# A change to a kernel

A Trainium2 kernel in raw Bass. Each change is traced through the code before it is run; then its result is given, and at the end why.

## The inputs

From the reference program:

~~~python
D_MODEL = 1024
BATCH = 1
SEQ = 256
DEPTH = 2
N_META = 16
D_MIX = D_MODEL
POOL_WIDTH = D_MIX // 4
POOL_WINDOWS = (2, 4, 8, 16)
POOL_GROUP = POOL_WIDTH // len(POOL_WINDOWS)
CONV_WIDTH = D_MIX // 4
CONV_K = 3
GLA_WIDTH = D_MIX // 2
GLA_HEADS = 4
GLA_DV = GLA_WIDTH // GLA_HEADS
GLA_DK = GLA_DV // 2
GLA_KW = GLA_HEADS * GLA_DK
GLA_GATE_RANK = 16
GLA_TAU = 16.0
GLA_CHUNK = 64
D_FF = 2816
FFN_RESID = 0.5
EPS = 1e-6
PROJ_SIZES = (POOL_WIDTH, CONV_WIDTH, CONV_WIDTH, CONV_WIDTH, GLA_KW, GLA_KW, GLA_WIDTH, GLA_GATE_RANK, GLA_WIDTH)
D_PROJ = sum(PROJ_SIZES)
kernel_name = 'hymba_pool_conv_gla_macaron_block'
_drawn_inputs = setup_inputs
def setup_inputs(seed: int = 0) -> dict:
    key = jax.random.key(seed)
    ks = jax.random.split(key, 22)
    f32 = jnp.float32
    nrm = lambda k, shape, s: jax.random.normal(k, shape, f32) * s
    gain = lambda k, shape: 1.0 + 0.02 * jax.random.normal(k, shape, f32)
    return {
        'x': nrm(ks[0], (BATCH, SEQ, D_MODEL), 1.0),
        'meta': nrm(ks[1], (N_META, D_MODEL), 1.0),
        'ffn1_pre': gain(ks[2], (DEPTH, D_MODEL)),
        'ffn1_post': gain(ks[3], (DEPTH, D_MODEL)),
        'ffn1_wg': nrm(ks[4], (DEPTH, D_MODEL, D_FF), D_MODEL ** -0.5),
        'ffn1_wu': nrm(ks[5], (DEPTH, D_MODEL, D_FF), D_MODEL ** -0.5),
        'ffn1_wd': nrm(ks[6], (DEPTH, D_FF, D_MODEL), D_FF ** -0.5),
        'mix_pre': gain(ks[7], (DEPTH, D_MODEL)),
        'mix_post': gain(ks[8], (DEPTH, D_MODEL)),
        'w_in': nrm(ks[9], (DEPTH, D_MODEL, D_PROJ), D_MODEL ** -0.5),
        'pool_w': nrm(ks[10], (DEPTH, len(POOL_WINDOWS), POOL_GROUP, POOL_GROUP), POOL_GROUP ** -0.5),
        'pool_scale': gain(ks[11], (DEPTH, POOL_WIDTH)),
        'conv_w': nrm(ks[12], (DEPTH, CONV_K, CONV_WIDTH), CONV_K ** -0.5),
        'gla_w2': nrm(ks[13], (DEPTH, GLA_GATE_RANK, GLA_KW), GLA_GATE_RANK ** -0.5),
        'gla_b2': nrm(ks[14], (DEPTH, GLA_KW), 0.01),
        'gla_norm': gain(ks[15], (DEPTH, GLA_WIDTH)),
        'w_out': nrm(ks[16], (DEPTH, D_MIX, D_MODEL), D_MIX ** -0.5),
        'ffn2_pre': gain(ks[17], (DEPTH, D_MODEL)),
        'ffn2_post': gain(ks[18], (DEPTH, D_MODEL)),
        'ffn2_wg': nrm(ks[19], (DEPTH, D_MODEL, D_FF), D_MODEL ** -0.5),
        'ffn2_wu': nrm(ks[20], (DEPTH, D_MODEL, D_FF), D_MODEL ** -0.5),
        'ffn2_wd': nrm(ks[21], (DEPTH, D_FF, D_MODEL), D_FF ** -0.5),
    }
def setup_inputs(seed=0):
    import zlib
    import numpy as np
    out = dict(_drawn_inputs(seed))
    spreads = {}
    factors = {'ffn1_post': 3.232,
     'mix_post': 2.691,
     'pool_scale': 12.181,
     'gla_b2': 8.0,
     'gla_norm': 13.593,
     'ffn2_pre': 4.072,
     'ffn2_post': 16.417}
    for name, (base, spread) in spreads.items():
        noise = np.random.default_rng([zlib.crc32(name.encode()), seed]).standard_normal(out[name].shape)
        drawn = base * np.exp(spread * noise) if base else spread * noise
        out[name] = __import__('jax').numpy.asarray(drawn.astype(out[name].dtype))
    for name, factor in factors.items():
        out[name] = (out[name] * factor).astype(out[name].dtype)
    return out
~~~

## The kernel

This version passes the check below. Parts that the changes do not touch are left out, as marked.

~~~python
from contextlib import ExitStack
import numpy as np
import concourse.bass as bass
from concourse import mybir
ALU = mybir.AluOpType
ACT = mybir.ActivationFunctionType
F32 = mybir.dt.float32
F32R = mybir.dt.float32r
I32 = mybir.dt.int32
U32 = mybir.dt.uint32
P = 128
NMETA = 16
D = 1024
KT = D // P
# ... lines 15 to 19 left out
RING = 4
UNIT = 2048
DOWN_K = (6, 6, 5, 5)
LAST_K = (4, 4, 4, 4, 4, 2)
# ... lines 24 to 30 stand in the diff
OUT = {name: n + 1 for n, name in enumerate(("q", "k", "pool", "cb", "cc", "cu", "g0", "g1"))}
EVACS = len(OUT)
POOL_WINDOWS = (2, 4, 8, 16)
# ... lines 34 to 38 left out
def shape_constants(T):
# ... lines 40 to 42 left out
    for g, w in enumerate(POOL_WINDOWS):
        at = P + (g // 2) * T
        c[(g % 2) * 64:(g % 2) * 64 + 64, at:at + T] = 1.0 / np.minimum(t + 1, w)
    s, t = np.arange(P)[:, None] % 32, np.arange(32)[None, :]
    at = P + 2 * T
# ... lines 48 to 52 left out
def trunk(nc, x, meta, ffn1_pre, ffn1_post, ffn1_wg, ffn1_wu, ffn1_wd, mix_pre, mix_post, w_in,
# ... lines 54 to 56 left out
    T = SEQ + NMETA
    DEPTH = w_in.shape[0]
    TAIL = T - 2 * P
    FFN_UNITS = 2 * GROUPS + 4 * len(DOWN_K)
    phases = []
    u0 = 0
    for layer in range(DEPTH):
        for kind in ("ffn1", "mix", "ffn2"):
            last = layer == DEPTH - 1
            phases.append(dict(
                kind=kind, layer=layer, u0=u0, b=len(phases),
                f=2 * layer + (kind == "ffn2"),
                m=layer,
                t_in=NMETA if last and kind == "ffn2" else 0,
                t_out=NMETA if last and kind != "ffn1" else 0))
            u0 += MIX_UNITS if kind == "mix" else FFN_UNITS
    NB = len(phases)
    def weights(ph):
        wg, wu, wd = (ffn1_wg, ffn1_wu, ffn1_wd) if ph["kind"] == "ffn1" else (ffn2_wg, ffn2_wu, ffn2_wd)
        tiled = lambda w: w[ph["layer"]].rearrange("(k p) n -> p k n", p=P)
        return tiled(wg), tiled(wu), tiled(wd)
    ctx = ExitStack()
    with ctx:
        def sb(name, shape, dt=F32):
            return ctx.enter_context(nc.sbuf_tensor(name, shape, dt))
        def sem(name):
            return ctx.enter_context(nc.semaphore(name))
        h = sb("h", [P, KT, T])
        x_hi = sb("x_hi", [P, KT, T], F32R)
        x_lo = sb("x_lo", [P, KT, T], F32R)
# ... lines 87 to 90 left out
        raw = sb("raw", [P, RING, UNIT])
        w_hi = sb("w_hi", [P, RING, UNIT], F32R)
        w_lo = sb("w_lo", [P, RING, UNIT], F32R)
        cst = sb("cst", [P, P + 2 * T + MASKED * 32])
        w_glow = sb("w_glow", [P, DEPTH * KT, NMETA])
# ... lines 96 to 101 stand in the diff
        wp = sb("wp", [P, DEPTH, 2, P])
        ident = cst[:, 0:P]
        inv_count = cst[:, P:P + 2 * T].rearrange("p (a t) -> p a t", a=2)
        r_mem = nc.dram_tensor("r_mem", [2 * DEPTH, 4, T // 4], F32, kind="Internal").ap()
        o_mem = nc.dram_tensor("o_mem", [DEPTH, HEADS, T], F32, kind="Internal").ap()
        sq_odd = sb("sq_odd", [P, 2, T])
        mean4 = sb("mean4", [P, T // 4])
        root4 = sb("root4", [P, T // 4])
# ... lines 110 to 112 left out
        def mask(n, rows, cols):
            at = P + 2 * T + n * 32
# ... lines 115 to 120 left out
        arena_at = nc.sbuf_base - arena_bytes
        laid = [0]
        def place(name, shape, dt=F32):
            n = 4 * int(np.prod(shape[1:]))
            t = nc.alloc_sbuf_tensor_at(name, shape, dt, offset=arena_at + laid[0])
            laid[0] += n
            assert laid[0] <= arena_bytes, (name, laid[0], arena_bytes)
            return t
# ... lines 129 to 135 stand in the diff
        par_rows = sq_odd[:, 0, 0:P]
        laid[0] = 0
        q = place("q", [P, 2, T])
# ... lines 139 to 169 left out
        ps = ctx.enter_context(nc.psum_tensor("ps", [P, 8, 512], F32))
        raw_in = [sem(f"raw_in{i}") for i in range(RING)]
        unit_hi = sem("unit_hi")
        unit_lo = sem("unit_lo")
        unit_used = sem("unit_used")
# ... lines 175 to 192 left out
        h_ready = sem("h_ready")
        xh_ready = sem("xh_ready")
        xl_ready = sem("xl_ready")
# ... lines 196 to 201 left out
        r_pre_in = sem("r_pre_in")
        o_stored = sem("o_stored")
        r_pre_out = sem("r_pre_out")
# ... lines 205 to 210 stand in the diff
        silu_done = sem("silu_done")
        up_evac = sem("up_evac")
        hid_mul = sem("hid_mul")
        hid_hi_ready = sem("hid_hi_ready")
        hid_lo_ready = sem("hid_lo_ready")
        pair_out = sem("pair_out")
# ... lines 217 to 266 left out
        C = {}
# ... lines 268 to 276 left out
        def col(name, layer, i):
            base, per = C[name]
            c = base + layer * per + i
            return par[:, c:c + 1]
        def load_rows(eng, name, src, per, landed):
# ... lines 282 to 286 left out
            eng.dma_start(par_rows[r0:r0 + DEPTH * per, :], by_tile).then_inc(landed, 16)
        def f32(ap):
            return ap.bitcast(F32)
        def quarters(x_, t0):
            return x_[:, t0:T].rearrange("p (j t) -> p j t", j=4)
        def squares(blk, pair):
            if phases[blk]["kind"] == "mix":
                return sq_odd if pair % 2 else dec[:, pair // 2]
            return sq_all[:, 2 * pair:2 * pair + 2]
        def spread(ph_t0, n):
# ... lines 297 to 302 stand in the diff
        def proj_from(ph, name):
            if name in ("q", "cb", "g0", "g1"):
                return ph["t_out"]
            return max(ph["t_out"] - 2, 0) if name in ("cc", "cu") else 0
# ... lines 307 to 309 left out
        def _(sp):
            def load(slot, value, *copies):
                sp.wait_ge(unit_lo, value)
                for dst, src in copies:
                    sp.dma_start(dst, src).then_inc(raw_in[slot], 16)
            def first_unit():
                wg, wu, _ = weights(phases[0])
                dst = raw[:, 0].rearrange("p (s k n) -> p s k n", s=2, k=4)
                sp.dma_start(meta_tok[:, :], meta).then_inc(meta_in, 16)
                for half in range(2):
# ... lines 320 to 322 left out
                    if half:
                        sp.dma_start(dst[:, 0, ks], wg[:, ks, 0:256]).then_inc(raw_in[0], 16)
                    sp.dma_start(dst[:, 1, ks], wu[:, ks, 0:256]).then_inc(raw_in[0] if half else first_up_in, 16)
# ... lines 326 to 340 left out
            for ph in phases:
# ... lines 342 to 384 left out
                else:
                    wi = w_in[layer].rearrange("(k p) n -> p k n", p=P)
                    wo = w_out[layer].rearrange("(k p) n -> p k n", p=P)
                    def block_unit(j, w, k0, nk, c0, n):
                        slot = (u0 + j) % RING
                        dst = raw[:, slot, 0:nk * n].rearrange("p (k n) -> p k n", k=nk)
# ... lines 391 to 405 left out
        def _(act):
# ... lines 407 to 415 left out
            load_table(ACT.Copy)
            def high(slot, n, arrived, free):
                act.wait_ge(raw_in[slot], arrived)
                act.wait_ge(unit_used, free)
                act.activation(w_hi[:, slot, 0:n], raw[:, slot, 0:n], ACT.Copy).then_inc(unit_hi, 1)
# ... lines 421 to 428 stand in the diff
            def pair_evac(blk, pair, bank, t0, sem_, count):
                src = ps[:, bank:bank + 2, 0:T - t0]
                mix = phases[blk]["kind"] == "mix"
                if pair < 3:
                    act.wait_ge(sem_, count)
                    dst = squares(blk, pair)
                    act.activation(dst[:, :, t0:T], src, ACT.Square).then_inc(sq_pair, 1)
                    act.activation(f[:, 2 * pair:2 * pair + 2, t0:T], src, ACT.Copy).then_inc(pair_out, 1)
                else:
                    if mix:
                        act.wait_ge(sq_used, phases[blk]["m"] + 1)
                    dst = squares(blk, 3)
                    act.wait_ge(tile_done, blk + 1)
# ... lines 442 to 447 stand in the diff
            def first_high():
                tiles = lambda w: w[:, 0].rearrange("p (s n) -> p s n", s=2)[:, :, 512:1024]
                act.wait_ge(raw_in[0], 32)
                act.activation(tiles(w_hi), tiles(raw), ACT.Copy).then_inc(unit_hi, 1)
# ... lines 452 to 471 left out
            for ph in phases:
                u0, layer, bnd, t0 = ph["u0"], ph["layer"], ph["b"], ph["t_in"]
                if bnd:
                    split_h(bnd, {"ffn1": "ffn1_pre", "mix": "mix_pre", "ffn2": "ffn2_pre"}[ph["kind"]], layer, t0)
                w4 = (T - t0) // 4
                act.wait_ge(ss_pre, bnd + 1)
                act.activation(mean4[:, 0:w4], ps[:, 4, 0:w4], ACT.Sqrt, bias=eps[:, :],
                               scale=1.0 / D).then_inc(pre_root, 1)
# ... lines 480 to 491 left out
                if ph["kind"] != "mix":
                    fi = ph["f"]
                    def group(parity, ua, i4, i32, idx, dst, first=False):
# ... lines 495 to 497 left out
                        act.wait_ge(gate_ready, idx)
# ... lines 499 to 502 left out
                        act.activation(dst, up[:, parity, :, t0:T], ACT.Copy).then_inc(hid_hi_ready, 1)
# ... lines 504 to 518 left out
                    for pair in range(KT // 2):
# ... lines 520 to 522 left out
                        for j in range(4):
                            u = d0 + 4 * pair + j + RING
                            if not last_pair:
# ... lines 526 to 531 stand in the diff
                    def ahead(j):
                        high_unit(u0 + j, UNIT)
                    def decays(j):
                        act.wait_ge(dec_arg, JOBS * m + j + 1)
                        n = T if j < TAILED or j == JOBS - 1 else 2 * P
                        if j == 0:
                            act.activation(inv_dec[:, :, :], dec[:, 0], ACT.Exp, scale=-1.0 / TAU).then_inc(inv_exp, 1)
# ... lines 539 to 541 left out
                    def scores_out(j):
                        act.wait_ge(job_mm, JOBS * m + j + 1)
                        bank = job_bank(j)
                        if j < JOBS - 2:
                            bs = 2 * BASE << (j - 1)
                            hf = bs // 2
                            for o in range(0, P, bs):
                                src = ps[o:o + hf, bank:bank + 2, 0:4 * hf].rearrange("p r (g t) -> p r g t", g=4)
                                dst = s_all[o:o + hf, :, :, o + hf:o + bs].rearrange("p c (a r) t -> p r (c a) t", r=2)
# ... lines 551 to 555 left out
                        else:
                            for c, at in ((0, 2 * P), (1, P)):
                                src = ps[:, bank:bank + 2, 2 * TAIL * c:2 * TAIL * (c + 1)]
# ... lines 559 to 626 left out
                    for n in range(2):
# ... lines 628 to 630 left out
                        if n == 0:
                            act.wait_ge(o_inv, m + 1)
                            act.dma_start(o_mem[m, :, t1:T], la[0:P:32, 1, t1:T]).then_inc(o_stored, 16)
# ... lines 634 to 637 left out
                    for a in range(4):
                        act.wait_ge(y_ready, 6 * m + a + 3)
                        high_y(x_hi[:, 4 + a, t1:T], y_head[:, a, t1:T])
                    ahead(13)
                    ahead(14)
                    load_table(ACT.Sqrt)
# ... lines 644 to 649 stand in the diff
                t_end = ph["t_out"] if ph["kind"] == "mix" else t0
                act.wait_ge(ss_post, bnd + 1)
                w4 = (T - t_end) // 4
                act.activation(mean4[:, 0:w4], ps[:, 3, 0:w4], ACT.Sqrt, bias=eps[:, :],
                               scale=1.0 / D).then_inc(post_root, 1)
        @block.vector
        def _(v_):
            own = [0]
            def mark(ins):
                ins.then_inc(dve, 1)
                own[0] += 1
                return own[0]
            def low(slot, n, count):
                v_.wait_ge(unit_hi, count)
                v_.tensor_tensor(w_lo[:, slot, 0:n], raw[:, slot, 0:n], f32(w_hi[:, slot, 0:n]), ALU.subtract)\
                  .then_inc(unit_lo, 1)
            def low_unit(u, n):
                low(u % RING, n, u + 1)
# ... lines 668 to 704 stand in the diff
                v_.reciprocal(root4[:, 0:w4], mean4[:, 0:w4]).then_inc(done, 1)
            def last_rows(u0):
                d0 = u0 + UP_UNITS
# ... lines 708 to 716 left out
                v_.wait_ge(unit_used, d0 + len(LAST_K) + RING)
# ... lines 718 to 722 left out
                for tt in range(2):
# ... lines 724 to 728 left out
                    v_.scalar_tensor_tensor(last_ms[:, tt, 0:1], moments[:, tt, 0:1], moments[:, tt, 0:1],
                                            moments[:, tt, 1:2], ALU.mult, ALU.add).then_inc(tok_ms, 1)
# ... lines 731 to 756 left out
            def first_low():
                tiles = lambda w: w[:, 0].rearrange("p (s n) -> p s n", s=2)[:, :, 512:1024]
                v_.wait_ge(unit_hi, 1)
                v_.tensor_tensor(tiles(w_lo), tiles(raw), f32(tiles(w_hi)), ALU.subtract).then_inc(unit_lo, 1)
# ... lines 761 to 766 left out
            v_.tensor_copy(par[:, 0:n_first], ps[:, 2, 0:n_first]).then_inc(par_ready, 1)
            v_.wait_ge(meta_tr, 1)
            v_.tensor_copy(h[:, :, 0:NMETA], ps[:, 3, 0:KT * NMETA].rearrange("p (k t) -> p k t", k=KT)).then_inc(meta_h, 1)
            def low_x(kk):
                v_.wait_ge(xh_ready, kk + 1)
                v_.scalar_tensor_tensor(x_lo[:, kk, :], h[:, kk, :], col("ffn1_pre", 0, kk),
                                        f32(x_hi[:, kk, :]), ALU.mult, ALU.subtract).then_inc(xl_ready, 1)
            def first_h(kk):
                v_.wait_ge(ends_tr, kk + 2)
                v_.tensor_copy(h[:, kk, NMETA:T], ps[:, 4 + kk % 4, 0:2 * P]).then_inc(h_ready, 1)
# ... lines 777 to 783 left out
            for kk in range(4):
                low_x(kk)
            for kk in range(4, KT):
                first_h(kk)
            low_unit(1, UNIT)
            for kk in range(4, KT):
# ... lines 790 to 797 stand in the diff
                if ph["kind"] != "mix":
# ... lines 799 to 811 stand in the diff
                    group(0, u0 + RING, 0, GROUPS * fi + 1, first=True)
                    with v_.Fori(0, GROUPS // 2) as i:
                        for g in (1, 2):
# ... lines 815 to 819 left out
                    for pair in range(KT // 2):
                        last_pair = pair == KT // 2 - 1
                        for j in range(4):
                            u = d0 + 4 * pair + j + RING
                            if not last_pair:
# ... lines 825 to 832 stand in the diff
                                             par[:, c0:c0 + DEPTH * KT].unsqueeze(2).to_broadcast([P, DEPTH * KT, NMETA]),
                                             ALU.mult).then_inc(glow_ready, 1)
                    t_end = t0
                else:
                    m, t_end = ph["m"], ph["t_out"]
                    t1, tz = t_end, proj_from(ph, "cc")
                    def ahead(j):
                        low_unit(u0 + j, UNIT)
# ... lines 841 to 876 left out
                    def k_decay(j):
# ... lines 878 to 882 left out
                        v_.tensor_tensor(keys(kd[:, j % 2]), keys(k), keys(d), ALU.mult).then_inc(k_dec, 1)
                    def take_scores(j):
                        v_.wait_ge(job_mm, JOBS * m + j + 1)
                        bank = job_bank(j)
                        src = ps[:, bank:bank + 2, 0:P].rearrange("p r (g t) -> p r g t", g=4)
# ... lines 888 to 896 left out
                    def low_y(n, kk, src):
                        v_.wait_ge(y_hi, 8 * m + n)
                        hi, lo = (yq_hi, yq_lo) if kk < 4 else (x_hi, x_lo)
                        v_.tensor_tensor(lo[:, kk, t1:T], src, f32(hi[:, kk, t1:T]), ALU.subtract).then_inc(y_lo, 1)
                    def out_of_psum(name, dst, bank, used, by=r_pre):
                        ta = proj_from(ph, name)
                        v_.wait_ge(unit_used, last_of(ph, used))
# ... lines 904 to 906 left out
                    for a in range(2):
                        w4 = T // 4
                        last = v_.tensor_scalar(la[:, a, :].rearrange("p (j t) -> p j t", j=4),
                                                ps[:, 4:8, a * w4:(a + 1) * w4], col("gla_b2", layer, a),
# ... lines 911 to 917 stand in the diff
                    v_.wait_ge(lt_step, 3 * m + 3)
                    flat = lambda x_: x_[:, :, :].rearrange("p a t -> p (a t)")
                    c = mark(v_.scalar_tensor_tensor(flat(la), flat(la), 0.0, flat(lt), ALU.min, ALU.subtract))
# ... lines 921 to 972 left out
                    for a in range(2):
                        v_.wait_ge(dve, c - 1 + a)
                        v_.tensor_tensor(c_cu[:, a, t1:T], c_cu[:, a, t1:T], c_b[:, a, t1:T], ALU.mult).then_inc(y_ready, 1)
# ... lines 976 to 981 left out
                    v_.reciprocal(la[:, 1, t1:T], la[:, 0, t1:T]).then_inc(o_inv, 1)
# ... lines 983 to 993 left out
                    for a in range(4):
                        v_.tensor_tensor(y_head[:, a, t1:T], y_head[:, a, t1:T], o_inverse[:, a, t1:T], ALU.mult)\
                          .then_inc(y_ready, 1)
# ... lines 997 to 1004 stand in the diff
                last.then_inc(pair_out, 1)
                invert(post_root, bnd + 1, post_inv, t_end)
                nx = phases[bnd + 1]
                new_h(bnd + 1, POST[ph["kind"]], PRE[nx["kind"]], layer, nx["layer"], t_end)
        @block.gpsimd
        def _(pool):
# ... lines 1011 to 1013 left out
            def add_squares(blk, pairs, t0):
                acc = squares(blk, 0)
                for pair in range(1, pairs):
                    pool.wait_ge(sq_pair, 5 * blk + pair + 1)
                    ins = pool.tensor_tensor(acc[:, :, t0:T], acc[:, :, t0:T], squares(blk, pair)[:, :, t0:T], ALU.add)
                    ins.then_inc(sq_step, 1)
# ... lines 1020 to 1023 left out
                pool.tensor_tensor(acc[:, 0, t0:T], acc[:, 0, t0:T], acc[:, 1, t0:T], ALU.add).then_inc(sq_acc, 1)
            step_ = [0]
            def add_h_squares(bnd, t0):
# ... lines 1027 to 1032 stand in the diff
                pool.wait_ge(sq_half, 2 * bnd)
                add(0, 2, 8).then_inc(sq_sum, 1)
                add(4, 5, 8).then_inc(sq_sum, 1)
                add(6, 7, 8).then_inc(sq_sum, 1)
            for ph in phases:
# ... lines 1038 to 1040 left out
                if ph["kind"] != "mix":
                    fi = ph["f"]
                    def group(parity, idx, dst_hi, dst_lo):
                        pool.wait_ge(silu_done, idx)
                        pool.wait_ge(up_evac, idx + 2)
                        pool.tensor_tensor(up[:, parity, :, t0:T], gate[:, parity, :, t0:T],
                                           up[:, parity, :, t0:T], ALU.mult).then_inc(hid_mul, 1)
# ... lines 1048 to 1117 left out
        def _(pe):
            def mm3(out_, wh, wl, xh, xl, first, last):
                pe.matmul(out_, wh, xh, start=first, stop=False)
                pe.matmul(out_, wh, xl, start=False, stop=False)
                return pe.matmul(out_, wl, xh, start=False, stop=last)
            def unit(slot, count, view, k_list, m_list, bank, xs, t0, k_first, k_last, high=None, low=None,
# ... lines 1124 to 1133 left out
                for n, ms_ in enumerate(m_sets):
                    for kk, kg in enumerate(k_list):
# ... lines 1136 to 1138 left out
                        if high:
                            pe.wait_ge(*high(kg))
# ... lines 1141 to 1155 left out
                last.then_inc(unit_used, 1)
            def up_view(slot):
                def view(w, kk, mm):
                    tiles = w[:, slot].rearrange("p (s k n) -> p s k n", s=2, k=4)
                    return tiles[:, mm // 2, kk, (mm % 2) * P:(mm % 2 + 1) * P]
                return view
            def k_view(slot, nk, n):
                def view(w, kk, mm):
                    return w[:, slot, 0:nk * n].rearrange("p (k n) -> p k n", k=nk)[:, kk, mm * P:(mm + 1) * P]
                return view
            def add_tile(bank, src, t0, first, last):
                w4 = (T - t0) // 4
                for j in range(4):
# ... lines 1169 to 1178 stand in the diff
                pe.wait_ge(sq_acc, blk + 1)
                if phases[blk]["kind"] == "mix":
                    pe.wait_ge(pair_out, 4 * blk + 2)
                add_tile(3, squares(blk, 0)[:, 0], t0, True, False)
                if phases[blk]["kind"] == "mix":
# ... lines 1184 to 1186 left out
            def sum_tile(blk, t0, n):
                pe.wait_ge(sq_pair, 5 * blk + 4 + n)
                last = add_tile(3, squares(blk, 3)[:, n], t0, False, n == 1)
                if n == 1:
                    last.then_inc(ss_post, 1)
            def opening(ph, view_of, t0):
                u0, bnd = ph["u0"], ph["b"]
                def first_token(mm):
                    return ph["t_out"] if ph["kind"] == "mix" and mm < 2 else t0
                def spread_pre():
                    pe.wait_ge(glow_out, ph["m"] + 1)
                    spread_roots(t0, pre_bc)
                def decay_gate():
                    pe.wait_ge(r_pre_out, ph["m"] + 1)
                    pe.wait_ge(mix_in, 96)
                    w4 = T // 4
                    for a in range(2):
                        for j in range(4):
                            rows_ = slice(32 * j, 32 * j + NMETA)
                            last = pe.matmul(ps[:, 4 + j, a * w4:(a + 1) * w4], w2[rows_, ph["layer"], a * P:(a + 1) * P],
                                             glow[rows_, :], start=True, stop=True)
                    last.then_inc(z_mm, 1)
                def with_low(j):
# ... lines 1210 to 1225 stand in the diff
                        for kk in k_list:
                            kg = 4 * j + kk
                            pe.wait_ge(xh_ready, kg + 1)
                            for mm in range(4):
# ... lines 1230 to 1240 left out
                    pe.wait_ge(unit_lo, 1 + RING)
                    products(w_lo, 0, (2, 3))
                    with_low(0)
                    pe.wait_ge(unit_hi, 2)
                    products(w_hi, 1, range(4))
                    pe.wait_ge(unit_lo, 2 + RING)
# ... lines 1247 to 1268 stand in the diff
                        last = add_tile(4, f[:, kk], t0, kk == 0, kk == KT - 1)
                last.then_inc(ss_pre, 1)
                if ph["kind"] == "mix":
                    pe.wait_ge(glow_ready, 1)
                    w4 = T // 4
                    for kk in range(KT):
                        for j in range(4):
                            last = pe.matmul(ps[32 * j:32 * j + NMETA, 5, 0:w4], w_glow[:, ph["layer"] * KT + kk, :],
# ... lines 1277 to 1286 stand in the diff
                    nk, k0 = LAST_K[j], sum(LAST_K[:j])
                    o = ps[:, 4 + 2 * half + tt, :]
                    rows_ = slice(NMETA + tt * P, NMETA + (tt + 1) * P)
                    w = lambda w_, kk: w_[:, u % RING, kk * 512:(kk + 1) * 512]
                    pe.wait_ge(unit_lo, u + 1 + RING)
                    for kk in range(nk):
                        kg = k0 + kk
                        if half == 0 and tt == 0:
                            pe.wait_ge(*hid_tile(kg))
# ... lines 1296 to 1305 left out
                for half in range(2):
                    for j in range(n if half == 0 else n - 2):
                        products(half, j, 0)
                        products(half, j, 1).then_inc(unit_used, 1)
# ... lines 1310 to 1318 left out
            def stay_warm(bank, products):
                for _ in range(products):
                    pe.matmul(ps[:, bank, 0:T], ones[:, 0:P], ones[:, :], start=True, stop=True)
# ... lines 1322 to 1345 left out
            for ph in phases:
                u0, layer, bnd, t0 = ph["u0"], ph["layer"], ph["b"], ph["t_in"]
                xs = (x_hi, x_lo)
                if ph["kind"] != "mix":
# ... lines 1350 to 1370 left out
                    for pair in range(KT // 2):
# ... lines 1372 to 1375 left out
                        if pair >= 2:
                            pe.wait_ge(pair_out, 4 * bnd + pair - 1)
                        k0 = 0
                        for j, nk in enumerate(DOWN_K):
# ... lines 1380 to 1383 left out
                            if pair == 3 and j == 3:
                                kw = dict(m_sets=[[0], [1]], after=[tile_done])
                            unit(u % RING, u + 1 + RING, k_view(u % RING, nk, 256), range(k0, k0 + nk), range(2),
                                 4 + 2 * (pair % 2), hid, t0, 0, FT - 1, **kw)
# ... lines 1388 to 1394 stand in the diff
                    t_end = t1
                    names = [n_ for n_, _ in PROJ]
                    def part(name, bank, k0, k1):
                        u = u0 + 2 + names.index(name)
                        view = k_view(u % RING, 8, 256)
                        ta = proj_from(ph, name)
                        if k0 == 0:
                            pe.wait_ge(unit_lo, u + 1 + RING)
# ... lines 1403 to 1406 left out
                        if k1 == KT:
                            last.then_inc(unit_used, 1)
# ... lines 1409 to 1414 left out
                    def job(j):
                        bank = job_bank(j)
# ... lines 1417 to 1520 left out
                    y_waits = dict(high=lambda kg: (y_hi, 8 * m + kg + 1), low=lambda kg: (y_lo, 8 * m + kg + 1))
# ... lines 1522 to 1524 left out
                    pe.wait_ge(og_done, m + 1)
                    out_unit(12, 4)
# ... lines 1527 to 1540 stand in the diff
def kernel(**inputs):
    import concourse.bacc as bacc
    from concourse.bass_utils import run_bass_kernel_spmd
# ... lines 1544 to 1552 left out
~~~

## The check

Each version is built for the chip and then run in the instruction-level simulator with its race detector on. The run must end, and the outputs must be finite and agree with the reference within bounds. A version can fail by a data race, a semaphore race, a deadlock, NaN or inf, wrong values, a read of memory that it has not written, or a refusal by the build. The simulator fills memory that was never written with NaN and refuses most reads of bytes that still belong to an earlier tile.

## Change 1, to the kernel above

~~~diff
--- before.py
+++ after.py
@@ -24,7 +24,9 @@
 LOG_DECAY_MIN = -50.0
 MIX_UNITS = 14
 TAU = 16.0
-WARM_START, WARM_BOUNDARY = 4, 3
+WARM_START = 4
+ORDER = (0, 1, 4, 5, 6, 7, 2, 3)
+AHEAD = (2, 3)
 C_QK = 1024
 C_GLOW = 2048
 PROJ = (("v0", 1536), ("v1", 1792), ("pool", 0), ("cb", 256), ("cc", 512), ("cu", 768), ("g0", 2064), ("g1", 2320))
@@ -96,6 +98,8 @@
         ones = sb("ones", [P, T])
         par = sb("par", [P, P])
         r_pre = sb("r_pre", [P, T])
+        r_post = sb("r_post", [P, T])
+        both_gains = sb("both_gains", [P, len(AHEAD) * (3 * DEPTH - 1)])
         eps = sb("eps", [P, 1])
         tables = sb("tables", [P, 32])
         w2 = sb("w2", [P, DEPTH, 256])
@@ -129,7 +133,9 @@
         hid_hi = place("hid_hi", [P, FT, T], F32R)
         hid_lo = place("hid_lo", [P, FT, T], F32R)
         gate = place("gate", [P, 2, 2, T])
+        low_at = arena_at + laid[0]
         up = place("up", [P, 2, 2, T])
+        up_lo = nc.alloc_sbuf_tensor_at("up_lo", [P, 4, T], F32R, offset=low_at)
         laid[0] = 0
         x_tok = place("x_tok", [P, 2, D])
         meta_tok = place("meta_tok", [NMETA, D])
@@ -205,6 +211,14 @@
         post_root = sem("post_root")
         post_inv = sem("post_inv")
         post_bc = sem("post_bc")
+        post_scaled = sem("post_scaled")
+        r_post_out = sem("r_post_out")
+        gains_ready = sem("gains_ready")
+        old_hi = sem("old_hi")
+        old_lo = sem("old_lo")
+        old_mm = sem("old_mm")
+        out_mm = sem("out_mm")
+        out_scaled = sem("out_scaled")
         eps_set = sem("eps_set")
         dve = sem("dve")
         gate_ready = sem("gate_ready")
@@ -297,6 +311,15 @@
             w = (T - ph_t0) // 4
             src = ps[:, 4:8, 0:w]
             return src if n == 1 else src.unsqueeze(1).to_broadcast([P, n, 4, w])
+        def lows(ph):
+            return x_lo if ph["kind"] == "mix" else up_lo
+        def spread_post(ph_t0):
+            return ps[:, 2:6, 0:(T - ph_t0) // 4]
+        POST = {"ffn1": "ffn1_post", "mix": "mix_post", "ffn2": "ffn2_post"}
+        PRE = {"ffn1": "ffn1_pre", "mix": "mix_pre", "ffn2": "ffn2_pre"}
+        def both(bnd, n):
+            c = len(AHEAD) * bnd + n
+            return both_gains[:, c:c + 1]
         def last_of(ph, what):
             return ph["u0"] + what + 1 + RING
         UP_UNITS = 2 * GROUPS
@@ -421,8 +444,14 @@
             def high_unit(u, n):
                 high(u % RING, n, 32 * (u // RING + 1), u + 1)
             def split_h(bnd, gain, layer, t0):
-                for kk in range(KT):
-                    act.wait_ge(h_ready, 8 * bnd + kk + 1)
+                act.wait_ge(post_scaled, bnd)
+                act.activation(quarters(r_post, t0), spread_post(t0), ACT.Copy).then_inc(r_post_out, 1)
+                for n, kk in enumerate(ORDER):
+                    act.wait_ge(h_ready, 8 * bnd + n + 1)
+                    if n == 0:
+                        act.wait_ge(old_mm, bnd)
+                    if kk == AHEAD[0]:
+                        act.wait_ge(out_mm, bnd)
                     act.activation(x_hi[:, kk, t0:T], h[:, kk, t0:T], ACT.Copy,
                                    scale=col(gain, layer, kk)).then_inc(xh_ready, 1)
                     act.activation(f[:, kk, t0:T], h[:, kk, t0:T], ACT.Square).then_inc(sq_ready, 1)
@@ -442,6 +471,16 @@
                     act.activation(dst[:, 0, t0:T], src[:, 0], ACT.Square).then_inc(sq_pair, 1)
                     act.wait_ge(sem_, count)
                     act.activation(dst[:, 1, t0:T], src[:, 1], ACT.Square).then_inc(sq_pair, 1)
+            def high_ahead(ph, t0):
+                nx = phases[ph["b"] + 1]
+                act.wait_ge(gains_ready, 1)
+                for n, kk in enumerate(AHEAD):
+                    act.activation(x_hi[:, n, t0:T], h[:, kk, t0:T], ACT.Copy,
+                                   scale=col(PRE[nx["kind"]], nx["layer"], kk)).then_inc(old_hi, 1)
+                act.wait_ge(pair_out, 4 * ph["b"] + 2)
+                for n, kk in enumerate(AHEAD):
+                    act.activation(x_hi[:, 2 + n, t0:T], f[:, kk, t0:T], ACT.Copy,
+                                   scale=both(ph["b"], n)).then_inc(old_hi, 1)
             def high_x(kk):
                 act.wait_ge(h_ready, kk + 1)
                 act.activation(x_hi[:, kk, :], h[:, kk, :], ACT.Copy, scale=col("ffn1_pre", 0, kk)).then_inc(xh_ready, 1)
@@ -526,6 +565,8 @@
                                 high_unit(u, DOWN_K[j] * 256)
                             elif j < 3 and bnd < NB - 1:
                                 high_unit(u, UNIT)
+                        if pair == 2:
+                            high_ahead(ph, t0)
                         pair_evac(bnd, pair, 4 + 2 * (pair % 2), t0, unit_used, last_of(ph, UP_UNITS + 4 * pair + 3))
                 else:
                     m, t1 = ph["m"], ph["t_out"]
@@ -644,6 +685,7 @@
                     ahead(15)
                     for pair in range(2):
                         pair_evac(bnd, pair, 2 * pair, t1, unit_used, last_of(ph, 11))
+                    high_ahead(ph, t1)
                     ahead(16)
                     pair_evac(bnd, 2, 4, t1, half_done, m + 1)
                     pair_evac(bnd, 3, 6, t1, unit_used, last_of(ph, 13))
@@ -668,37 +710,62 @@
             def tok(r, a, t0):
                 return r[:, t0:T].unsqueeze(1).to_broadcast([P, a, T - t0])
             def new_h(bnd, post, pre, layer, layer_pre, t0):
-                def low_x(kk):
-                    v_.wait_ge(xh_ready, 8 * bnd + kk + 1)
+                def low_x(n):
+                    kk = ORDER[n]
+                    v_.wait_ge(xh_ready, 8 * bnd + n + 1)
                     v_.scalar_tensor_tensor(x_lo[:, kk, t0:T], h[:, kk, t0:T], col(pre, layer_pre, kk),
                                             f32(x_hi[:, kk, t0:T]), ALU.mult, ALU.subtract).then_inc(xl_ready, 1)
                 c = {}
-                def scale(kk, n):
-                    v_.wait_ge(pair_out, 4 * (bnd - 1) + kk // 2 + 1)
-                    fq = f[:, kk, t0:T].rearrange("p (j t) -> p j t", j=4) if n == 1 else \
-                        f[:, kk:kk + 2, t0:T].rearrange("p k (j t) -> p k j t", j=4)
-                    c[kk] = c[kk + n - 1] = mark(v_.tensor_tensor(fq, fq, spread(t0, n), ALU.mult))
                 def add(kk):
-                    v_.wait_ge(dve, c[kk])
+                    if kk == ORDER[0]:
+                        v_.wait_ge(post_scaled, bnd)
+                    else:
+                        v_.wait_ge(dve, c[kk])
                     v_.scalar_tensor_tensor(h[:, kk, t0:T], f[:, kk, t0:T], col(post, layer, kk),
                                             h[:, kk, t0:T], ALU.mult, ALU.add).then_inc(h_ready, 1)
+                def scale_pair(kk):
+                    v_.wait_ge(pair_out, 4 * (bnd - 1) + kk // 2 + 1)
+                    c[kk] = c[kk + 1] = mark(v_.tensor_tensor(f[:, kk:kk + 2, t0:T], f[:, kk:kk + 2, t0:T],
+                                                              tok(r_post, 2, t0), ALU.mult))
                 v_.wait_ge(post_bc, bnd)
-                for kk in range(KT):
-                    if kk < 2:
-                        scale(kk, 1)
-                    elif kk % 2 == 0:
-                        scale(kk, 2)
-                    add(kk)
-                for kk in range(6):
-                    low_x(kk)
+                v_.wait_ge(pair_out, 4 * (bnd - 1) + 1)
+                v_.tensor_tensor(quarters(f[:, 0], t0), quarters(f[:, 0], t0), spread_post(t0), ALU.mult)\
+                  .then_inc(post_scaled, 1)
+                add(0)
+                v_.wait_ge(r_post_out, bnd)
+                c[1] = mark(v_.tensor_tensor(f[:, 1, t0:T], f[:, 1, t0:T], r_post[:, t0:T], ALU.mult))
+                add(1)
+                for n in range(2, KT, 2):
+                    scale_pair(ORDER[n])
+                    add(ORDER[n])
+                    add(ORDER[n + 1])
+                v_.wait_ge(out_mm, bnd)
+                if phases[bnd]["kind"] == "mix":
+                    tq = phases[bnd]["t_out"]
+                    v_.tensor_tensor(q[:, :, tq:T], ps[:, 6:8, tq:T], tok(r_post, 2, tq), ALU.mult).then_inc(out_scaled, 1)
+                else:
+                    v_.tensor_tensor(gate[:, 0, :, t0:T], ps[:, 6:8, 0:T - t0], tok(r_post, 2, t0), ALU.mult)\
+                      .then_inc(out_scaled, 1)
+                for n in range(6):
+                    low_x(n)
                 invert(pre_root, bnd + 1, pre_inv, phases[bnd]["t_in"])
                 if phases[bnd]["kind"] == "mix":
                     v_.wait_ge(pre_inv, bnd + 1)
                     v_.wait_ge(glow_mm, phases[bnd]["m"] + 1)
                     w4 = T // 4
                     v_.tensor_tensor(glow, ps[:, 5, 0:w4], root4[:, 0:w4], ALU.mult).then_inc(glow_out, 1)
-                for kk in range(6, KT):
-                    low_x(kk)
+                for n in range(6, KT):
+                    low_x(n)
+            def low_ahead(ph, t0):
+                nx, lo = phases[ph["b"] + 1], lows(ph)
+                for n, kk in enumerate(AHEAD):
+                    v_.wait_ge(old_hi, 4 * ph["b"] + n + 1)
+                    v_.scalar_tensor_tensor(lo[:, n, t0:T], h[:, kk, t0:T], col(PRE[nx["kind"]], nx["layer"], kk),
+                                            f32(x_hi[:, n, t0:T]), ALU.mult, ALU.subtract).then_inc(old_lo, 1)
+                for n, kk in enumerate(AHEAD):
+                    v_.wait_ge(old_hi, 4 * ph["b"] + n + 3)
+                    v_.scalar_tensor_tensor(lo[:, 2 + n, t0:T], f[:, kk, t0:T], both(ph["b"], n),
+                                            f32(x_hi[:, 2 + n, t0:T]), ALU.mult, ALU.subtract).then_inc(old_lo, 1)
             def invert(root, count, done, t0):
                 w4 = (T - t0) // 4
                 v_.wait_ge(root, count)
@@ -790,8 +857,6 @@
                 low_x(kk)
             low_unit(2, UNIT)
             invert(pre_root, 1, pre_inv, 0)
-            POST = {"ffn1": "ffn1_post", "mix": "mix_post", "ffn2": "ffn2_post"}
-            PRE = {"ffn1": "ffn1_pre", "mix": "mix_pre", "ffn2": "ffn2_pre"}
             for ph in phases:
                 u0, layer, bnd, t0 = ph["u0"], ph["layer"], ph["b"], ph["t_in"]
                 low_unit(u0 + 3, UNIT)
@@ -799,13 +864,19 @@
                     fi = ph["f"]
                     def group(parity, ua, i4, idx, first=False):
                         low(ua % RING, UNIT, i4 + (ua + 1))
+                        g_src = ps[:, 4 * parity:4 * parity + 2, 0:T - t0]
+                        if first and bnd:
+                            v_.wait_ge(unit_used, i4 + (ua + 2))
+                            v_.wait_ge(out_scaled, bnd)
+                            n = mark(v_.tensor_tensor(gate[:, 0, :, t0:T], g_src, gate[:, 0, :, t0:T], ALU.add))
+                            v_.wait_ge(dve, n)
+                            g_src = gate[:, 0, :, t0:T]
                         if first:
                             v_.wait_ge(r_pre_in, 16 * (fi + 1))
                         v_.wait_ge(unit_used, i4 + (ua + 2))
                         v_.wait_ge(hid_lo_ready, idx)
                         bank = 4 * parity
-                        v_.tensor_tensor(gate[:, parity, :, t0:T], ps[:, bank:bank + 2, 0:T - t0],
-                                         tok(r_pre, 2, t0), ALU.mult).then_inc(gate_ready, 1)
+                        v_.tensor_tensor(gate[:, parity, :, t0:T], g_src, tok(r_pre, 2, t0), ALU.mult).then_inc(gate_ready, 1)
                         v_.tensor_tensor(up[:, parity, :, t0:T], ps[:, bank + 2:bank + 4, 0:T - t0],
                                          tok(r_pre, 2, t0), ALU.mult).then_inc(up_evac, 1)
                         low((ua + 1) % RING, UNIT, i4 + (ua + 2))
@@ -825,8 +896,16 @@
                                 low_unit(u, DOWN_K[j] * 256)
                             elif j < 3 and bnd < NB - 1:
                                 low_unit(u, UNIT)
+                        if pair == 2:
+                            low_ahead(ph, t0)
                         if bnd == 0 and pair == 1:
                             other_parameters()
+                            for n in range(NB - 1):
+                                c1 = C[POST[phases[n]["kind"]]][0] + KT * phases[n]["layer"] + AHEAD[0]
+                                c2 = C[PRE[phases[n + 1]["kind"]]][0] + KT * phases[n + 1]["layer"] + AHEAD[0]
+                                last = v_.tensor_tensor(both_gains[:, len(AHEAD) * n:len(AHEAD) * (n + 1)],
+                                                        par[:, c1:c1 + len(AHEAD)], par[:, c2:c2 + len(AHEAD)], ALU.mult)
+                            last.then_inc(gains_ready, 1)
                             v_.wait_ge(glow_in, 16 * DEPTH)
                             c0 = C["mix_pre"][0]
                             v_.tensor_tensor(w_glow[:, :, :], w_glow[:, :, :],
@@ -911,7 +990,10 @@
                                                 TAU * LOG_DECAY_MIN, ALU.add, ALU.max)
                     last.then_inc(z_out, 1)
                     v_.wait_ge(unit_used, last_of(ph, 1))
-                    v_.scalar_tensor_tensor(q[:, :, t1:T], ps[:, 0:2, t1:T], 0.125, tok(r_pre, 2, t1), ALU.mult, ALU.mult)\
+                    v_.wait_ge(out_scaled, bnd)
+                    c = mark(v_.tensor_tensor(q[:, :, t1:T], ps[:, 0:2, t1:T], q[:, :, t1:T], ALU.add))
+                    v_.wait_ge(dve, c)
+                    v_.scalar_tensor_tensor(q[:, :, t1:T], q[:, :, t1:T], 0.125, tok(r_pre, 2, t1), ALU.mult, ALU.mult)\
                       .then_inc(m_evac, 1)
                     v_.wait_ge(r2_out, m + 1)
                     out_of_psum("k", k[:, :, :], 2, 1, by=r_sq)
@@ -997,8 +1079,10 @@
                         if a > 0:
                             low_y(a + 4, 3 + a, y_head[:, a - 1, t1:T])
                     low_y(8, 7, y_head[:, 3, t1:T])
-                    for j in range(12, 17):
+                    for j in range(12, 16):
                         ahead(j)
+                    low_ahead(ph, t1)
+                    ahead(16)
                 for n in range(2):
                     v_.wait_ge(sq_pair, 5 * bnd + 4 + n)
                     last = v_.tensor_copy(f[:, 6 + n, t_end:T], ps[:, 6 + n, 0:T - t_end])
@@ -1027,6 +1111,7 @@
                 def add(dst, src, of_h):
                     pool.wait_ge(sq_ready, 8 * bnd + src + 1)
                     pool.wait_ge(h_ready, 8 * bnd + of_h)
+                    dst, src = ORDER[dst], ORDER[src]
                     return pool.tensor_tensor(f[:, dst, t0:T], f[:, dst, t0:T], f[:, src, t0:T], ALU.add)
                 add(0, 1, 4).then_inc(sq_half, 1)
                 add(2, 3, 6).then_inc(sq_half, 1)
@@ -1169,10 +1254,10 @@
                     ins = pe.matmul(ps[32 * j:32 * j + 32, bank, 0:w4], ones[:, 0:32],
                                     src[:, t0 + j * w4:t0 + (j + 1) * w4], start=first, stop=last)
                 return ins
-            def spread_roots(t0, done):
+            def spread_roots(t0, done, bank=4):
                 w4 = (T - t0) // 4
                 for j in range(4):
-                    ins = pe.matmul(ps[:, 4 + j, 0:w4], ones[32 * j:32 * j + 1, 0:P], root4[32 * j:32 * j + 1, 0:w4],
+                    ins = pe.matmul(ps[:, bank + j, 0:w4], ones[32 * j:32 * j + 1, 0:P], root4[32 * j:32 * j + 1, 0:w4],
                                     start=True, stop=True)
                 ins.then_inc(done, 1)
             def sum_pairs(blk, t0):
@@ -1210,16 +1295,24 @@
                     view = view_of((u0 + j) % RING)
                     for kk in range(4):
                         kg = 4 * j + kk
-                        if ph["kind"] == "mix" and kg == 2:
-                            spread_pre()
-                        if ph["kind"] == "mix" and kg == 5:
-                            decay_gate()
-                        pe.wait_ge(xl_ready, 8 * bnd + kg + 1)
+                        pe.wait_ge(xl_ready, kg + 1)
                         for mm in range(4):
-                            ta = first_token(mm)
-                            last = pe.matmul(ps[:, mm, ta - t0:T - t0], view(w_hi, kk, mm), x_lo[:, kg, ta:T],
+                            last = pe.matmul(ps[:, mm, 0:T], view(w_hi, kk, mm), x_lo[:, kg, :],
                                              start=False, stop=kg == KT - 1)
                     last.then_inc(unit_used, 1)
+                def low_products():
+                    for n, kg in enumerate(ORDER):
+                        if ph["kind"] == "mix" and n == 2:
+                            spread_pre()
+                        if ph["kind"] == "mix" and n == 5:
+                            decay_gate()
+                        view = view_of((u0 + kg // 4) % RING)
+                        pe.wait_ge(xl_ready, 8 * bnd + n + 1)
+                        for mm in range(2 if kg in AHEAD else 0, 4):
+                            ta = first_token(mm)
+                            last = pe.matmul(ps[:, mm, ta - t0:T - t0], view(w_hi, kg % 4, mm), x_lo[:, kg, ta:T],
+                                             start=False, stop=kg == (7 if mm < 2 else AHEAD[-1]))
+                    last.then_inc(unit_used, 2)
                 def first_units():
                     def products(w, j, k_list):
                         view = view_of(j)
@@ -1247,22 +1340,22 @@
                     products(w_lo, 1, range(4))
                 if bnd == 0:
                     first_units()
-                for j in range(2 if bnd else 0):
-                    slot = (u0 + j) % RING
-                    view = view_of(slot)
-                    pe.wait_ge(unit_lo, u0 + j + 1 + RING)
-                    for kk in range(4):
-                        kg = 4 * j + kk
-                        pe.wait_ge(xh_ready, 8 * bnd + kg + 1)
-                        for mm in range(4):
-                            ta = first_token(mm)
-                            o = ps[:, mm, ta - t0:T - t0]
-                            pe.matmul(o, view(w_hi, kk, mm), x_hi[:, kg, ta:T], start=kg == 0, stop=False)
-                            pe.matmul(o, view(w_lo, kk, mm), x_hi[:, kg, ta:T], start=False, stop=False)
                 if bnd:
+                    pe.wait_ge(r_post_out, bnd)
+                    pe.wait_ge(unit_lo, u0 + 2 + RING)
+                for n, kg in enumerate(ORDER if bnd else ()):
+                    view = view_of((u0 + kg // 4) % RING)
+                    pe.wait_ge(xh_ready, 8 * bnd + n + 1)
+                    for mm in range(2 if kg in AHEAD else 0, 4):
+                        ta = first_token(mm)
+                        o = ps[:, mm, ta - t0:T - t0]
+                        pe.matmul(o, view(w_hi, kg % 4, mm), x_hi[:, kg, ta:T], start=n == 0 and mm >= 2, stop=False)
+                        pe.matmul(o, view(w_lo, kg % 4, mm), x_hi[:, kg, ta:T], start=False, stop=False)
+                if bnd:
+                    pe.wait_ge(out_scaled, bnd)
                     for n in range(3):
                         pe.wait_ge(sq_sum, 3 * (bnd - 1) + n + 1)
-                        last = add_tile(4, f[:, (0, 4, 6)[n]], t0, n == 0, n == 2)
+                        last = add_tile(4, f[:, ORDER[(0, 4, 6)[n]]], t0, n == 0, n == 2)
                 else:
                     pe.wait_ge(sq_ready, KT)
                     for kk in range(KT):
@@ -1277,10 +1370,18 @@
                                              h[:, kk, j * w4:(j + 1) * w4], start=kk == 0, stop=kk == KT - 1)
                     last.then_inc(glow_mm, 1)
                 if bnd:
-                    with_low(0)
-                    with_low(1)
+                    low_products()
                 else:
                     with_low(1)
+            def ahead_of(ph, nx, m_list, src, tile, bank):
+                view = up_view(nx["u0"] % RING) if nx["kind"] != "mix" else k_view(nx["u0"] % RING, 4, 512)
+                ta = nx["t_out"] if nx["kind"] == "mix" else nx["t_in"]
+                at = ta - nx["t_in"]
+                n, kk, lo = 2 * src + tile, AHEAD[tile], lows(ph)
+                for mm in m_list:
+                    last = mm3(ps[:, bank + mm, at:at + T - ta], view(w_hi, kk, mm), view(w_lo, kk, mm), x_hi[:, n, ta:T],
+                               lo[:, n, ta:T], tile == 0, src == 1 and tile == 1)
+                return last
             def last_down(d0, hid_tile, ups):
                 def products(half, j, tt):
                     u = d0 + len(LAST_K) * half + j
@@ -1388,7 +1489,6 @@
                             k0 += nk
                     sum_pairs(bnd, t0)
                     sum_tile(bnd, t0, 0)
-                    sum_tile(bnd, t0, 1)
                     t_end = t0
                 else:
                     m, t1 = ph["m"], ph["t_out"]
@@ -1527,14 +1627,19 @@
                     out_unit(13, 4, m_sets=[[0, 1], [2], [3]], after=[half_done, tile_done])
                     sum_pairs(bnd, t1)
                     sum_tile(bnd, t1, 0)
-                    sum_tile(bnd, t1, 1)
-                stay_warm(2, 1)
-                pe.wait_ge(post_root, bnd + 1)
-                stay_warm(3, 1)
+                nx = phases[bnd + 1]
+                pe.wait_ge(unit_lo, nx["u0"] + 1 + RING)
+                pe.wait_ge(old_lo, 4 * bnd + 2)
+                ahead_of(ph, nx, [0], 0, 0, 0)
+                sum_tile(bnd, t_end, 1)
+                ahead_of(ph, nx, [1], 0, 0, 0)
+                ahead_of(ph, nx, [0, 1], 0, 1, 0).then_inc(old_mm, 1)
                 pe.wait_ge(post_inv, bnd + 1)
                 pe.wait_ge(pair_out, 4 * bnd + 4)
-                spread_roots(t_end, post_bc)
-                stay_warm(3, WARM_BOUNDARY)
+                spread_roots(t_end, post_bc, 2)
+                pe.wait_ge(old_lo, 4 * bnd + 4)
+                ahead_of(ph, nx, [0, 1], 1, 0, 6)
+                ahead_of(ph, nx, [0, 1], 1, 1, 6).then_inc(out_mm, 1)
 _INS = ["x", "meta", "ffn1_pre", "ffn1_post", "ffn1_wg", "ffn1_wu", "ffn1_wd", "mix_pre", "mix_post", "w_in",
         "pool_w", "pool_scale", "conv_w", "gla_w2", "gla_b2", "gla_norm", "w_out",
         "ffn2_pre", "ffn2_post", "ffn2_wg", "ffn2_wu", "ffn2_wd"]
~~~

### Trace

1. Hunks in order.
 - Constants: `ORDER`, `AHEAD`; `WARM_BOUNDARY` goes.
 - SBUF: `r_post` (1088 B per partition), `both_gains` (10 columns), `up_lo` over the bytes of `up`.
 - Eight semaphores.
 - Helpers `lows`, `spread_post` (banks 2-5), `both`.
 - ACT: `split_h` reordered, new `high_ahead` into `x_hi` slots 0-3, called in ffn and mix.
 - DVE: `new_h` reordered, new `low_ahead`, a scaled read of banks 6-7, `both_gains`, a changed first ffn group and q evacuation.
 - Pool: indices through `ORDER`.
 - PE: `spread_roots` gets a bank; `low_products`, a new opening loop, `ahead_of`; `stay_warm` leaves the boundary.

2. Algebra. The new h is h + f·r_post·post, and x is that times pre. For tiles 2 and 3, `high_ahead` stores pre·h in slots 0,1 and post·pre·f in slots 2,3. `ahead_of` with src 0 goes to banks 0,1 and with src 1 to banks 6,7. The latter is multiplied by `r_post` and added, so the products for mm 0,1 are complete. For mm 2,3 the loops take all eight tiles. Index n = 2*src+tile matches the slots. `both` uses columns 2·bnd+n, at most 9 of 10, from gain columns starting at `AHEAD[0]`.

3. Accumulation flags. In banks 0,1 the start is at src 0, tile 0; the opening loop has `start=n == 0 and mm >= 2`, so it adds to them. The interleaved `sum_tile` touches bank 3 only, and the Trainium skill's PSUM page limits a `first_mm` clear to its own bank. Stops: for mm<2 at kg 7, since 2,3 are skipped; for mm≥2 at kg 3, last in `ORDER`. Banks 6,7 start at tile 0 and stop at tile 1.

4. Token ranges. For ffn1 to the last mix, ta=16, t_in=0, at=16, and the readers take `ps[:, 6:8, tq:T]` and `ps[:, 0:2, t1:T]` with 16. For the last mix to ffn2, ta=16, at=0, width 256, and `0:T - t0` is 256. `split_h` t0 (next t_in) equals `t_end` at every boundary.

5. Can ACT overwrite `x_hi` while PE reads it? In ffn, `high_ahead` runs after `pair_evac(1)`, which waited for `unit_used` of down unit 7, past all up matmuls. In mix, the output products read `yq_hi` for kk<4 and `x_hi` 4-7. Later, slots 0,1 wait `old_mm` and slot 2 waits `out_mm`, after PE's last read of slots 2,3. Closed.

6. Low parts. For mix `low_ahead` writes `x_lo` 0-3, unused by the output products. For ffn it writes `up_lo` over `up`. Pool's last read of `up` makes the hidden low part that PE waited for in the down units of pair 0; ACT waited on those, and DVE waits `old_hi`. Transitively closed. The next `x_lo` writes come after `v_.wait_ge(out_mm, bnd)`.

7. f and h. Does DVE rescale f[2:4] under ACT's read? `low_ahead` has waited `old_hi` 4b+4, so ACT has finished. ACT's reads of f follow its own wait `pair_out` 4b+2. `add` for tiles 2,3 comes later on DVE, so h is old when read.

8. Banks at the boundary. Are banks 0,1 free for `ahead_of`? In mix they hold pair 0; `sum_pairs` waits `pair_out` 4·blk+2, both pairs evacuated. In ffn the last group's values passed through hid before the last products of down pair 0. The spread into 2-5: bank 3 was read by ACT before `post_inv`; banks 4,5 were evacuated before `pair_out` 4b+4. Banks 6,7 were copied by DVE under that same count.

9. Can ACT and DVE collide on banks 2-5? DVE reads, increments `post_scaled`; ACT waits on it, copies, increments `r_post_out`; PE waits on that before writing banks 2,3 and 4. DVE's read of 6,7 increments `out_scaled`, and PE waits for it before `add_tile(4, ...)`, ahead of the spread into 4-7 and any second group.

10. DVE same-engine reads. The Trainium skill's VectorE page says a same-engine read after write needs a semaphore. `add(0)` waits `post_scaled`; tiles 1-7 wait `dve` at `c[kk]`; the gate sum waits `n`, then is rescaled in place; q waits `out_scaled`, then `dve` at c. `both_gains` is read by DVE only after `old_hi`, which follows ACT's `gains_ready`. Its reads of `par` follow `other_parameters`, whose body is left out; the printed w_glow product also reads `par` behind it, behind only a DMA wait.

11. Pool sums. With ORDER: f0+=f1, f4+=f5, f0+=f4, f6+=f7, f2+=f3. PE reads `ORDER[0,4,6]` = 0, 6, 2. All eight squares are counted once. `sq_ready` and `h_ready` count by n on both sides.

12. Deadlock, boundary. ACT order in mix: pairs 0,1, `high_ahead`, `ahead(16)`. DVE: `ahead(15)`, `low_ahead`, `ahead(16)`. PE's units 12,13 need lows issued before `low_ahead`. PE waits `old_lo` 4b+2 before the second `sum_tile`; neither engine needs `ss_post` to give it. In ffn at bnd 0, ACT waits `gains_ready` at pair 2, DVE gives it at pair 1. `out_mm` needs no new h. No cycle.

13. Deadlock, opening. `low_products` releases two units at its end with `then_inc(unit_used, 2)`, where the first was released earlier, before `decay_gate`. Does anything before `r_pre_out` need unit 0's release? DVE's `glow_out` is inside `new_h` and does not. The ACT lines between the pre root and the mix work are left out, so this stays an open risk. The skill's overview says compute semaphores increment by 1, yet nothing printed shows the builder refusing 2; every waiter uses `wait_ge`, satisfied by a jump.

14. Gate and q early writes. `gate[:, 0]` and q lie in the arena. q covers the start of `hid_hi`, whose down products are finished by `out_mm`. After mix, the gate bytes may hold mix tensors, whose PE and ACT uses lead into `ss_post` and `post_root`. The mix placements are left out; whether another mix tensor overlaps q early is not visible.

15. Legality and space. New DVE operations have at most one PSUM tensor input; GpSimd touches none; matmul widths are at most 272. Growth is about 1.1 KiB and the total cannot be formed. The last phase has its own path in `last_down`, and the unguarded `phases[bnd + 1]` in DVE shows it leaves the loop before.

16. Weighing. No printed line gives a fault. The riskiest new access is ACT's overwrite of `x_hi` slots 0-3 under `ahead_of`, closed by the waits on `old_mm` and `out_mm`. The remaining risks are the late double release and unseen arena overlaps. A pass is forecast.

Verdict before the run: it passes the check (chance of passing: 79 in 100).

### Result

The version passed the check. It also gave the right result on a Trainium2 chip.

## Why change 1 passed

A near version failed with a data race:

~~~text
RaceCondition: Single-core race (core 0)
WRITE(w_hi) without proper synchronization with prior op READ(w_hi) which is PE instruction #1827, but this WRITE is only synchronized with PE instructions through #1826.
Prior Instruction I-4452 :  PE Matmult wait:S[xl_ready]>=15 out=[dt.float32@ps_set+1024:[[4096, 128], [1, 272]]] in=[dt.float32r@x_lo_set+544:[[2176, 128], [1, 272]], dt.float32r@w_hi_set+5376:[[8192, 128], [1, 128]]] start_tensor_calc=False stop_tensor_calc=False tile_size=(128, 128) tile_position=(0, 0) 
[cut]
~~~

From that version to this one:

~~~diff
--- before.py
+++ after.py
@@ -1313,7 +1313,5 @@
                             last = pe.matmul(ps[:, mm, ta - t0:T - t0], view(w_hi, kg % 4, mm), x_lo[:, kg, ta:T],
                                              start=False, stop=kg == (7 if mm < 2 else AHEAD[-1]))
-                        if kg == 7:
-                            last.then_inc(unit_used, 1)
-                    last.then_inc(unit_used, 1)
+                    last.then_inc(unit_used, 2)
                 def first_units():
                     def products(w, j, k_list):
~~~

The fragile place is the release of the two opening weight units. `ORDER` is (0, 1, 4, 5, 6, 7, 2, 3), so `low_products` reads tiles 0 and 1 from unit `u0`, then all of the next unit, then tiles 2 and 3 from unit `u0` again. ACT refills a slot once `act.wait_ge(unit_used, free)` holds. For unit `u0 + RING`, `free` is `u0 + 5`, which is exactly the count that the first release inside the opening reaches (`last_of(ph, 0)` is the same `u0 + 1 + RING`).

The near version raised `unit_used` by one at `kg == 7`, with tiles 2 and 3 still unread. Its message fits: `xl_ready>=15` is 8·1+6+1, so boundary 1, n = 6, tile 2. `x_lo_set+544` is 2·272, and `ps_set+1024` is bank 2. `w_hi_set+5376` is slot 2 (4096) plus 1280, that is kk 2 and mm 2 in the 4×512 view. The write is ordered only through #1826, and this read is #1827, the first after the `kg == 7` group. The writer is not named; it is likely ACT's `high` on unit `u0 + RING`.

`last.then_inc(unit_used, 2)` releases both units after the final read. The deciding rule, from the code, is that `unit_used` is a count in unit order, so its next value always frees `u0` first, whichever unit finished.

The trace in hindsight. The forecast was right. Step 13 came nearest: it saw both units released by `then_inc(unit_used, 2)`, but weighed this only as a deadlock risk and never noted that tiles 2 and 3 make it necessary. Step 16 placed the riskiest access at `x_hi` slots 0-3 and counted the double release as a risk, though it is the protection. The pass settles for this build and run the increment by 2, the wait cycle of step 13 and the arena overlap of step 14. Steps 6 and 14 rested on left-out lines (the making of the hidden low part, the arena placements); step 10 partly so, through `other_parameters`.

To carry over. When a change reorders reads across ring slots that share one counting semaphore, find the last read of each slot in the new order and check that no increment lets the count free a slot before it. A slot visited first may now be finished last.
